# A change to a kernel

A Trainium2 kernel in raw Bass. Each change is traced through the code before it is run; then its result is given, and at the end why.

## The inputs

From the reference program:

~~~python
D_MODEL = 1024
BATCH = 1
SEQ = 256
DEPTH = 2
CHUNK = 64
N_A = DEPTH // 2
N_B = DEPTH - N_A
N_DENSE = (DEPTH + 1) // 2
N_MOE = DEPTH // 2
GMLP_CHUNK = 128
A_FFN = 6 * D_MODEL
A_HALF = A_FFN // 2
A_GROUPS = 8
A_GROUP_DIM = A_HALF // A_GROUPS
B_HEAD_DIM = 64
B_HEADS = D_MODEL // B_HEAD_DIM
Q_BLOCK = 128
D_FF = ((8 * D_MODEL // 3 + 255) // 256) * 256
N_EXPERTS = 8
TOP_K = 2
D_EXPERT = 7 * D_MODEL // 2
RMS_EPS = 1e-6
NEG_INF = -1e30
HEAD_DIM = 64
ROT_DIM = HEAD_DIM // 4
ROPE_THETA = 500000.0
DIL_GROUPS = ((128, 1), (512, 4), (2048, 16))
HEADS_PER_DIL_GROUP = 2
N_HEADS_A = len(DIL_GROUPS) * HEADS_PER_DIL_GROUP
N_HEADS_B = 6
N_HEADS_M = 4
MOBA_BLOCK = 256
MOBA_TOPK = 3
MOBA_Q_CHUNK = 32
N_MEM = 256
D_FF_2 = 4 * D_MODEL
N_BRANCH = 3
WIDTH_A = N_HEADS_A * HEAD_DIM
WIDTH_A_OUT = HEADS_PER_DIL_GROUP * HEAD_DIM
WIDTH_B = N_HEADS_B * HEAD_DIM
WIDTH_M = N_HEADS_M * HEAD_DIM
D_IN = 3 * WIDTH_A + 3 * WIDTH_B + WIDTH_M + N_BRANCH * D_MODEL
def setup_inputs(seed=0):
    out = dict(first_inputs(seed))
    for name, value in second_inputs(seed + 1).items():
        if name != "x":
            out[name + "_2"] = value
    return out
def setup_inputs(seed=0):
    import zlib
    import numpy as np
    out = dict(_drawn_inputs(seed))
    spreads = {}
    factors = {'a_v_norm_g': 3.173,
     'kv_norm_g': 8.0,
     'kv_b_f': 3.658,
     'k_norm_g': 3.925,
     'b_norm_g': 4.478,
     'q_norm_g': 8.0,
     'norm_mix_2': 3.945,
     'norm_mem_2': 8.0}
    for name, (base, spread) in spreads.items():
        noise = np.random.default_rng([zlib.crc32(name.encode()), seed]).standard_normal(out[name].shape)
        drawn = base * np.exp(spread * noise) if base else spread * noise
        out[name] = jnp.asarray(drawn.astype(out[name].dtype))
    for name, factor in factors.items():
        out[name] = (out[name] * factor).astype(out[name].dtype)
    return out
~~~

## The kernel

This version passes the check below. Parts that the changes do not touch are left out, as marked.

~~~python
import itertools
from contextlib import ExitStack
import concourse.bass as bass
from concourse import mybir
F32 = mybir.dt.float32
F32R = mybir.dt.float32r
BF16 = mybir.dt.bfloat16
I32 = mybir.dt.int32
U32 = mybir.dt.uint32
ALU = mybir.AluOpType
ACT = mybir.ActivationFunctionType
AX = mybir.AxisListType
P = 128
S = 256
NT = S // P
D = 1024
# ... lines 17 to 27 left out
HEADS = D // HD
N_EXP = 8
D_EXP = 3584
NS = D_EXP // BANK
SLOTS = P
# ... lines 33 to 41 left out
UNIT = 2048
# ... lines 43 to 57 left out
    two = lambda *k: [(*k, 0), (*k, 1)]
# ... lines 59 to 103 left out
    last = [None, None]
# ... lines 105 to 123 left out
NORMS = {k: n for n, k in enumerate(["A", "V", "F", "KV", "K", "Q", "M", "X", "Mem", "U"])}
LATE = {k: n for n, k in enumerate(["A", "F", "KV", "M", "X", "Mem", "U"])}
XRS = {k: n for n, k in enumerate(["O0", "Y0", "Y"])}
H_STAGE = {k: n for n, k in enumerate(["A", "F", "B", "X", "U"])}
# ... lines 128 to 133 left out
            keys += [("dn", g - 1, i) for i in range(2)]
    return keys + [("dn", N_STEP - 1, i) for i in range(2)]
EXPERT = expert_units()
# ... lines 137 to 143 stand in the diff
    out = []
    for t in range(NT):
        n = 8 // (t + 1)
# ... lines 147 to 185 left out
BESIDE1 = [[0, 1], [2], [3], [4], [6], [5], [7]]
AHEAD1 = [("bi", 2, 0), ("bi", 2, 1), ("bi", 2, 1), ("bi", 2, 1), ("bi", 3, 0), None, None]
# ... lines 188 to 194 stand in the diff
            return ctx.enter_context(nc.sbuf_tensor(name, shape, dt))
        def sem(name):
            return ctx.enter_context(nc.semaphore(name))
        def two_views(name, shape):
            offset = (nc.sbuf_base + 31) // 32 * 32
            rounded = sb(name + "_r", shape, F32R)
            return nc.alloc_sbuf_tensor_at(name, shape, F32, offset=offset), rounded
        raw = sb("raw", [P, RING, UNIT])
        w_hi = sb("w_hi", [P, RING, UNIT], F32R)
        w_lo = sb("w_lo", [P, RING, UNIT], F32R)
        h = sb("h", [P, NT, D])
        xr, xr_hi = two_views("xr", [P, NT, D])
        x_hi = sb("x_hi", [P, KC, S], F32R)
        x_lo = sb("x_lo", [P, KC, S], F32R)
        t_hi = sb("t_hi", [P, KC, S], F32R)
        t_lo = sb("t_lo", [P, KC, S], F32R)
        gu = sb("gu", [P, NT, BANK])
        pr = sb("pr", [P, NT, BANK])
        arena = sb("arena", [P, 6 * NT * D])
        qz, qzr = two_views("qz", [P, HEADS, S])
        kT, kTr = two_views("kT", [P, KC, S])
        cst = sb("cst", [P, N_CST])
        sml = sb("sml", [P, N_SML])
        identb = sb("identb", [P, P], BF16)
        maskb = sb("maskb", [P, N_MASK, P], BF16)
        wf2 = sb("wf2", [P, KC, 2 * HEADS], F32R)
        wr2 = wf2[:, :, 0:2 * N_EXP]
        ss = sb("ss", [P, NT])
        var = sb("var", [P, 2 * HEADS])
        sd = sb("sd", [P, 2 * HEADS])
        rs = sb("rs", [P, 2 * HEADS])
        rsn = sb("rsn", [P, len(LATE), NT])
        ssv = sb("ssv", [P, NT, NA])
        nmx = sb("nmx", [P, 2, 8])
        sums = sb("sums", [P, NT, HEADS])
# ... lines 230 to 235 stand in the diff
        iota8 = cst[:, C_IOTA:C_IOTA + N_EXP]
        ones = cst[:, C_ONES:C_ONES + P]
        ones2 = cst[:, C_ONES:C_ONES + S]
        mask_f = gu[:, :, :].rearrange("p t n -> p (t n)")[:, 0:N_MASK * P]
        def slab(n, width=NT * D, at=0):
            return arena[:, n * NT * D + at:n * NT * D + at + width]
        v_a = slab(0, NT * A_HALF).rearrange("p (t n) -> p t n", t=NT)
        gv_b = slab(3, A_HALF)
        wsT = slab(4, A_GROUPS * P, at=D).rearrange("p (g i) -> p g i", g=A_GROUPS)
        ws = slab(5, A_GROUPS * P).rearrange("p (g j) -> p g j", g=A_GROUPS)
        wsr = slab(5).rearrange("p (t g i) -> p t g i", t=NT, g=A_GROUPS)
        k_t = slab(0).rearrange("p (t n) -> p t n", t=NT)
        v_t = slab(1).rearrange("p (t n) -> p t n", t=NT)
        q_t = slab(2).rearrange("p (t n) -> p t n", t=NT)
        gate_t = slab(3).rearrange("p (t n) -> p t n", t=NT)
        sq_t = slab(4).rearrange("p (t n) -> p t n", t=NT)
        k_more = slab(5).rearrange("p (h n) -> p h n", h=KC)
        fz, fa, fe, ncum = [qz[:, i, :] for i in range(4)]
        wf = kT[:, 0, 0:KC * HEADS].rearrange("p (k n) -> p k n", k=KC)
        wr = kT[:, 1, 0:KC * N_EXP].rearrange("p (k n) -> p k n", k=KC)
        gq = slab(3, 1)
# ... lines 257 to 264 left out
        hg = slab(0).rearrange("p (t d) -> p t d", t=NT)
        gm_b = slab(1, D)
        lg = slab(1, NT * 8, at=D).rearrange("p (t n) -> p t n", t=NT)
        mx8 = slab(1, NT * 8, at=D + 16).rearrange("p (t n) -> p t n", t=NT)
        mi8 = slab(1, NT * 8, at=D + 32).bitcast(U32).rearrange("p (t n) -> p t n", t=NT)
        mif = slab(1, NT * 8, at=D + 48).rearrange("p (t n) -> p t n", t=NT)
        gw = slab(1, NT * 4, at=D + 64).rearrange("p (t n) -> p t n", t=NT)
        one1 = slab(1, NT * 8, at=D + 80).rearrange("p (t n) -> p t n", t=NT)
        chosen = slab(1, NT * 8, at=D + 96).rearrange("p (t n) -> p t n", t=NT)
        gate1 = slab(1, NT * 8, at=D + 112).rearrange("p (t n) -> p t n", t=NT)
        gate2 = slab(1, NT * 8, at=D + 128).rearrange("p (t n) -> p t n", t=NT)
        gates = slab(1, NT * 16, at=D + 144).rearrange("p (t n) -> p t n", t=NT)
        place = slab(1, NT * 16, at=D + 176).rearrange("p (t n) -> p t n", t=NT)
        most = slab(1, 2, at=D + 208)
        both_places = slab(1, NT * 8, at=D + 224).rearrange("p (t n) -> p t n", t=NT)
        first_place = slab(1, NT * 8, at=D + 240).rearrange("p (t n) -> p t n", t=NT)
        two_places = slab(1, NT * 2, at=D + 256).rearrange("p (t n) -> p t n", t=NT)
        in_last = slab(1, NT * 2, at=D + 260).rearrange("p (t n) -> p t n", t=NT)
# ... lines 283 to 289 stand in the diff
        gat = slab(3, NT * 3 * D).rearrange("p (t n) -> p t n", t=NT)
        rot = pr[:, :, :].rearrange("p t n -> p (t n)")[:, 0:768].rearrange("p (f g h r) -> p f g h r", f=4, g=2, h=12)
        gfin = slab(0, D)
        Y = ctx.enter_context(nc.psum_tensor("Y", [P, 4, BANK], F32))
# ... lines 294 to 304 left out
        def gathered(e):
            slot = e % 3
            if slot == 2:
                return t_hi[:, :, SLOTS:2 * SLOTS], t_lo[:, :, SLOTS:2 * SLOTS]
            tok = slice(slot * SLOTS, (slot + 1) * SLOTS)
# ... lines 310 to 312 left out
                return T[:, 3 - f, :]
            return Y[:, 3 - f % 2, :]
# ... lines 315 to 321 stand in the diff
            return 8 * m + 2 * f + half + 1
        def expert_tokens_no(e):
# ... lines 324 to 348 left out
        xr_split = sem("xr_split")
        s_mem = sem("s_mem")
        s_gfin = sem("s_gfin")
        s_zero = sem("s_zero")
# ... lines 353 to 371 left out
        h_done = sem("h_done")
# ... lines 373 to 430 left out
        e_disp = sem("e_disp")
        e_gath = sem("e_gath")
# ... lines 433 to 441 left out
        e_yhi = sem("e_yhi")
        y_zero = sem("y_zero")
# ... lines 444 to 449 stand in the diff
        y_added = sem("y_added")
        e_half = sem("e_half")
# ... lines 452 to 487 left out
        def h_no(stage, t, l=None):
            n = H_STAGE[stage] * NT + t + 1
            return n if l is None else l * (2 * NT) + n
# ... lines 491 to 511 left out
        def late(key, t):
            return rsn[:, LATE[key], t:t + 1]
# ... lines 514 to 548 left out
        def _(sp):
# ... lines 550 to 561 left out
            sp.sem_inc(e_lo, E_RAW)
            npass = sp.alloc_register("npass")
            with sp.Fori(0, npass) as ps:
                base = sp.snap(ps * N_EU)
# ... lines 566 to 573 left out
            units = sp.snap(passes * N_EU + (E_RAW - RING + 1))
            for l in range(DEPTH):
                for u in range(N_FIRST, N_FIRST + N_LAYER):
                    if l == 0 and u < N_FIRST + RING:
                        sp.wait_ge(e_lo, units + (u - N_FIRST))
                    if u == N_FIRST + RING:
                        sp.wait_ge(h_done, h_no("X", 1, l))
                        sp.dma_start(memr, mem.rearrange("b (t p) d -> p (b t) d", p=P)).then_inc(s_mem, 16)
                    sp.wait_ge(lo_ready, l * N_LAYER + (u + 1 - RING))
                    sp.dma_start(raw[:, unit_slot(u), :], w_layer[l, u - N_FIRST]).then_inc(loaded[unit_slot(u)], 16)
# ... lines 584 to 591 left out
        def _(pool):
# ... lines 593 to 597 left out
                pool.dma_start(gv_b[:, cols], gv_d[cols].partition_broadcast(P)).then_inc(s_gv[c], 16)
            pool.dma_start(mask_f, masks_d).then_inc(s_mask, 16)
            pool.dma_start(cst[:, P:N_CST], cst_d[:, P:N_CST]).then_inc(s_rest, 16)
# ... lines 601 to 606 stand in the diff
            pool.wait_ge(pv_done, item_no(N_I1 - 1))
            pool.dma_start(gm_b, gm_d.partition_broadcast(P)).then_inc(s_gm, 16)
            pool.wait_ge(s_gm, 16)
            for t in range(NT):
                pool.wait_ge(h_done, h_no("B", t))
                pool.tensor_tensor(hg[:, t, :], h[:, t, :], gm_b, ALU.mult).then_inc(hg_ready, 1)
            pool.wait_ge(hg_ready, NT)
            pool.memset(gm_b[0:1, :], 0.0).then_inc(y_zero, 1)
# ... lines 615 to 629 stand in the diff
            pool.memset(qz[:, :, :], 0.0).then_inc(s_zero, 1)
            for l in range(DEPTH):
                if l == DEPTH - 1:
                    pool.wait_ge(pv_done, item_no(N_I2 - 1, l))
                    pool.dma_start(gfin, gfin_d.partition_broadcast(P)).then_inc(s_gfin, 16)
                for t in range(NT):
                    pool.wait_ge(branch, pj_no(2, t, l))
                    pool.tensor_tensor(xr[:, t, :], gat[:, t, 0:D], gat[:, t, 2 * D:3 * D], ALU.add).then_inc(two_sums, 1)
            pool.wait_ge(s_gfin, 16)
            pool.wait_ge(h_done, h_no("X", 1, DEPTH))
            pool.tensor_tensor(gu[:, 0, :], h[:, 1, 0:BANK], gfin[:, 0:BANK], ALU.mult).then_inc(gated_half, 1)
        @block.scalar
        def _(act):
# ... lines 643 to 661 left out
            def split_rows(name, dest, gain, l=None, groups=4, start=0):
                for g in range(start, groups):
# ... lines 664 to 666 left out
                    if gain is None:
                        last = act.activation(dest[:, k0:k0 + 4, tok], T[:, b, :].rearrange("p (k n) -> p k n", k=4), ACT.Copy)
                    else:
                        for i in range(4):
                            last = act.activation(dest[:, k0 + i, tok], T[:, b, i * P:(i + 1) * P], ACT.Copy,
# ... lines 672 to 738 left out
            def split_o0(dest, l=None):
                for g in range(2):
                    act.wait_ge(o0_scaled, half_no(g, l))
                    act.activation(dest[:, chunks_of(g, l), 0:P], turned_rows(0, g, l), ACT.Copy).then_inc(o0_hi, 1)
# ... lines 743 to 746 left out
            def split_o1(dest, g, l=None):
                act.wait_ge(o1_scaled, half_no(g, l))
                act.activation(dest[:, chunks_of(g, l), P:S], turned_rows(1, g, l), ACT.Copy).then_inc(o1_hi, 1)
# ... lines 750 to 774 left out
            act.dma_start(ident, cst_d[:, C_ID:C_ID + P]).then_inc(s_const, 16)
# ... lines 776 to 790 left out
            root("A", NT)
            for c in range(NA):
                evac(("av", c), lambda t: v_a[:, t, c * BANK:(c + 1) * BANK], ACT.Gelu, pair(c), "A")
# ... lines 794 to 801 left out
            mlp("au", "ad", NA, 4, 2, ACT.Gelu, "A", beside=spatial)
# ... lines 803 to 808 left out
            def evac_part(key, banks):
                name, c = key
# ... lines 811 to 816 stand in the diff
            evac_part(QKVG[1], pair(1))
            act.wait_ge(f_z, 1)
# ... lines 819 to 824 left out
            def odd_heads(name, dest, g, gain):
                act.wait_ge(t_filled, filled((name, g)))
                act.activation(dest(g, 1), turned_heads(name, g, 1), ACT.Copy, scale=gain[HD:P, :]).then_inc(odd_done, 1)
# ... lines 828 to 843 left out
            def beside1(i):
                if i in (-1, 2):
                    evac_part(*{-1: (QKVG[5], pair(0)), 2: (QKVG[6], side)}[i])
                if i == 4:
                    act.wait_ge(bi_tile0, 1)
                    act.activation(gate_t[:, 0, BANK:2 * BANK], side[0], ACT.Sigmoid,
                                   scale=late("KV", 0)).then_inc(gate_tile0, 1)
# ... lines 851 to 855 left out
            act.activation(gate_t[:, 1, BANK:2 * BANK], side[1], ACT.Sigmoid, scale=late("KV", 1)).then_inc(proj_out, 1)
# ... lines 857 to 866 left out
            for t in range(NT):
                act.wait_ge(hg_ready, t + 1)
                act.activation(xr_hi[:, t, :], hg[:, t, :], ACT.Copy, scale=late("M", t)).then_inc(xr_rounded, 1)
# ... lines 870 to 872 left out
            act.activation(gw[:, :, 3:4], gw[:, :, 0:1], ACT.Sigmoid).then_inc(r_exp, 1)
            act.activation(sd[:, 10:11], ones[:, 0:1], ACT.Silu)
            act.wait_ge(unit_used, N_FIRST)
            act.sem_inc(e_used, RING)
            def gather_hi(m, f, half, n):
                act.wait_ge(e_gath, n)
                dest = gathered(2 * m + half)[0]
                act.activation(dest[:, 2 * f:2 * f + 2, :], turned_gather(m, f, half), ACT.Copy).then_inc(e_ghi, 1)
            def output(e):
                if e == 0:
                    act.wait_ge(y_added, ps + 1)
# ... lines 884 to 890 left out
                act.dma_start(y_rows[at:at + SLOTS, :], y_sb).then_inc(y_out, 16)
# ... lines 892 to 963 left out
            for l in range(DEPTH):
# ... lines 965 to 990 left out
                act.wait_ge(s_zero, 2)
# ... lines 992 to 1024 left out
        def _(dve):
# ... lines 1026 to 1031 left out
            def lo(u, l=None):
                s = unit_slot(u)
                dve.wait_ge(hi_ready, u + 1 if l is None else l * N_LAYER + (u + 1))
                dve.tensor_tensor(w_lo[:, s, :], raw[:, s, :], w_hi[:, s, :].bitcast(F32), ALU.subtract).then_inc(lo_ready, 1)
# ... lines 1036 to 1048 left out
            def row_factors(key, l=None):
                dve.tensor_scalar(var[:, 0:NT], ss[:, 0:NT], 1.0 / D, EPS, ALU.mult, ALU.add).then_inc(n_var, 1)
# ... lines 1051 to 1080 left out
            def split_o0(hi_d, lo_d, l=None):
# ... lines 1082 to 1085 left out
                for g in range(2):
                    dve.wait_ge(o0_hi, half_no(g, l))
                    k = chunks_of(g, l)
                    dve.tensor_tensor(lo_d[:, k, 0:P], turned_rows(0, g, l), hi_d[:, k, 0:P].bitcast(F32),
                                      ALU.subtract).then_inc(o0_done, 1)
# ... lines 1091 to 1101 left out
            def split_o1(hi_d, lo_d, g, l=None):
                dve.wait_ge(o1_hi, half_no(g, l))
                k = chunks_of(g, l)
                dve.tensor_tensor(lo_d[:, k, P:S], turned_rows(1, g, l), hi_d[:, k, P:S].bitcast(F32),
                                  ALU.subtract).then_inc(o1_done, 1)
# ... lines 1107 to 1133 left out
            def mlp_unturned(l):
# ... lines 1135 to 1139 left out
                for c in range(1, NU):
# ... lines 1141 to 1160 left out
                    for p in range(2):
                        dve.wait_ge(m_hi, unturned(c, p, l))
                        cols = hidden_columns(c % 2, p)
                        dve.tensor_tensor(t_lo[:, cols, :].rearrange("p k n -> p (k n)"), pr[:, p, :],
                                          t_hi[:, cols, :].rearrange("p k n -> p (k n)").bitcast(F32),
                                          ALU.subtract).then_inc(m_lo, 1)
                ahead(("md", NU - 2, 1), l)
            def split_hidden(key, chunks, l=None):
                buf = key[1] % 2
                for b in range(chunks // 2):
# ... lines 1171 to 1173 left out
                    dve.tensor_tensor(t_lo[:, sl, :].rearrange("p k n -> p (k n)"), T[:, T_BANK[k], :],
                                      t_hi[:, sl, :].rearrange("p k n -> p (k n)").bitcast(F32),
                                      ALU.subtract).then_inc(t_done, 1)
            def add_and_split(before, key, after, name, gain, l=None):
                ahead(before, l)
                dve.wait_ge(y_tile, sums_no(key[0], l))
                add_tile(0).then_inc(h_done, 1)
                split_rows(name, x_hi, x_lo, gain, l, groups=2)
                dve.wait_ge(unit_used, used(key, l))
                add_tile(1).then_inc(h_done, 1)
# ... lines 1184 to 1191 left out
            def after_h(stage, l=None):
                dve.wait_ge(h_done, h_no(stage, NT - 1, l))
# ... lines 1194 to 1227 left out
            for kc in range(KC):
                u, q = kc // 4, kc % 4
                dve.wait_ge(na_hi, kc + 1)
                dve.scalar_tensor_tensor(x_lo[:, kc, :], T[:, kc % 2, q // 2 * S:(q // 2 + 1) * S],
                                         sml[:, G_A + kc:G_A + kc + 1], x_hi[:, kc, :].bitcast(F32),
                                         ALU.mult, ALU.subtract).then_inc(na_lo if q < 2 else t_done, 1)
                dve.wait_ge(*((part_hi, 3 * u + q + 1) if q < 3 else (hi_ready, u + 1)))
                dve.tensor_tensor(w_lo[:, u, quarter(q)], raw[:, u, quarter(q)], w_hi[:, u, quarter(q)].bitcast(F32),
                                  ALU.subtract).then_inc(part_lo if q < 3 else lo_ready, 1)
# ... lines 1237 to 1264 left out
            dve.tensor_copy(identb[:, :], ident).then_inc(s_bf, 1)
# ... lines 1266 to 1269 left out
            dve.tensor_scalar(var[:, 0:NT], ss[:, :], 1.0 / A_HALF, EPS, ALU.mult, ALU.add).then_inc(n_var, 1)
# ... lines 1271 to 1275 left out
            for j in range(0, NT * A_GROUPS, 2):
                t, g = j // A_GROUPS, j % A_GROUPS
                dve.wait_ge(t_filled, filled(("sp", j)))
                dve.tensor_scalar(v_a[:, t, g * A_GD:(g + 1) * A_GD], spatial_bank(j),
                                  sml[:, G_BT + g:G_BT + g + 1], None, ALU.add).then_inc(sp_v, 1)
            dve.wait_ge(sp_v, A_GROUPS * NT // 2)
            dve.wait_ge(sp_a, A_GROUPS * NT // 2)
            dve.sem_inc(t_done, NT * A_GROUPS)
# ... lines 1284 to 1299 left out
            dve.tensor_tensor(wf2[:, :, HEADS:2 * HEADS], wf, wf2[:, :, 0:HEADS].bitcast(F32),
                              ALU.subtract).then_inc(f_wf, 1)
            def head_norm(rows, key, after):
# ... lines 1303 to 1307 left out
                dve.tensor_scalar(var[:, :], var[:, :], 1.0 / HD, EPS, ALU.mult, ALU.add).then_inc(n_var, 1)
# ... lines 1309 to 1330 left out
            dve.tensor_tensor(wr2[:, :, N_EXP:2 * N_EXP], wr, wr2[:, :, 0:N_EXP].bitcast(F32),
                              ALU.subtract).then_inc(r_wr, 1)
            dve.wait_ge(f_e, 1)
            dve.tensor_scalar(fa[0:HEADS, :], fe[0:HEADS, :], 1.0, None, ALU.add).then_inc(f_z, 1)
# ... lines 1335 to 1338 left out
            dve.tensor_tensor_scan(ncum[0:HEADS, :], ones2[0:HEADS, :], fa[0:HEADS, :], 0.0, ALU.mult, ALU.subtract).then_inc(ncum_ready, 1)
            def even_heads(name, dest, g, gain):
                dve.wait_ge(t_filled, filled((name, g)))
                dve.tensor_scalar(dest(g, 0), turned_heads(name, g, 0), gain[0:HD, :], None, ALU.mult).then_inc(t_done, 1)
# ... lines 1343 to 1364 left out
            def lo_part(u, n):
                s = unit_slot(u)
                half = slice(n * UNIT // 2, (n + 1) * UNIT // 2)
# ... lines 1368 to 1397 left out
            add_tile(0).then_inc(h_done, 1)
            def squares(t):
                dve.wait_ge(h_done, h_no("B", t))
# ... lines 1401 to 1405 left out
            add_tile(1).then_inc(h_done, 1)
# ... lines 1407 to 1411 left out
            dve.wait_ge(rs_ready, rs_no("M"))
# ... lines 1413 to 1428 left out
            for t in range(NT):
                last = dve.scalar_tensor_tensor(gw[:, t, 0:1], mx8[:, t, 1:2], mx8[:, t, 0:1], late("M", t),
                                                ALU.subtract, ALU.mult)
            last.then_inc(r_diff, 1)
            def dispatch(m):
                for t in range(NT):
                    for half in range(2):
                        e = 2 * m + half
                        last = dve.tensor_scalar(disp[m % 2][:, t, half * SLOTS:(half + 1) * SLOTS], iota,
                                                 place[:, t, e:e + 1], None, ALU.is_equal)
                last.then_inc(e_disp, 1)
            def row_remainder(t):
                dve.wait_ge(xr_rounded, t + 1)
                dve.scalar_tensor_tensor(xr_lo[:, t, :], hg[:, t, :], late("M", t), xr_hi[:, t, :].bitcast(F32),
                                         ALU.mult, ALU.subtract).then_inc(xr_split, 1)
# ... lines 1444 to 1446 left out
            order(dve.scalar_tensor_tensor(place[:, :, 0:N_EXP], U[:, :, 16:16 + N_EXP], 1.0, chosen, ALU.add, ALU.mult))
            order(dve.tensor_scalar(place[:, :, 0:N_EXP], place[:, :, 0:N_EXP], -1.0, None, ALU.add))
            dispatch(0)
            row_remainder(1)
            order(dve.tensor_reduce(most[:, 0:1], U[:, 0, 32:32 + N_EXP], AX.X, ALU.max))
            order(dve.tensor_scalar(most[:, 1:2], most[:, 0:1], SLOTS + 0.5, 1.0, ALU.is_gt, ALU.add))
            dve.tensor_copy(npass_i[:, :], most[:, 1:2]).then_inc(r_done, 1)
            def gate_table(g0):
                dve.wait_ge(r_exp, 1)
                for t in range(NT):
                    dve.tensor_scalar(gate1[:, t, :], iota8, mif[:, t, 0:1], gw[:, t, 2:3], ALU.is_equal, ALU.mult)
                    last = dve.tensor_scalar(gate2[:, t, :], iota8, mif[:, t, 1:2], gw[:, t, 3:4], ALU.is_equal, ALU.mult)
                last.then_inc(g_step, 1)
                dve.wait_ge(g_step, g0 + 1)
                dve.tensor_tensor(gates[:, :, 0:N_EXP], gate1, gate2, ALU.add).then_inc(g_step, 1)
                dve.wait_ge(g_step, g0 + 2)
            def gather_lo(m, f, half, n):
                dve.wait_ge(e_ghi, n)
                rounded, dest = gathered(2 * m + half)
                k = slice(2 * f, 2 * f + 2)
                dve.tensor_tensor(dest[:, k, :], turned_gather(m, f, half), rounded[:, k, :].bitcast(F32),
                                  ALU.subtract).then_inc(e_glo, 1)
            def add_gated(e, j, bank):
                hs = h[:, j // 2, j % 2 * BANK:(j % 2 + 1) * BANK]
                return dve.scalar_tensor_tensor(hs, bank, gates[:, j // 2, e:e + 1], hs, ALU.mult, ALU.add)
            passed = [0]
            def in_pass(ins):
# ... lines 1474 to 1502 stand in the diff
                places = place[:, :, 0:N_EXP]
                dve.tensor_scalar(places, places, -float(SLOTS), None, ALU.add).then_inc(e_pass, 1)
                dve.wait_ge(e_pass, ps + 1)
                dispatch(0)
            dve.sem_inc(y_added, 1)
            npass = dve.alloc_register("npass")
            with dve.Fori(0, npass) as ps:
                back0 = dve.snap(ps * (16 * 2 * NT))
                y_step0 = dve.snap(ps * Y_STEPS)
                base = dve.snap(ps * N_EU)
                step0 = dve.snap(ps * N_STEP)
                gath0 = dve.snap(ps * (4 * N_EXP))
                k = 0
                def e_lo_next():
# ... lines 1517 to 1519 left out
                    dve.tensor_tensor(w_lo[:, s, :], e_raw(k), w_hi[:, s, :].bitcast(F32), ALU.subtract).then_inc(e_lo, 1)
# ... lines 1521 to 1531 left out
                        gather_lo(0, f, 1, gath0 + gathered_no(0, f, 1))
                for g in range(N_STEP):
# ... lines 1534 to 1541 stand in the diff
                    if g == 1:
                        e_ahead(EU["up", 1, 1])
                        second_expert((2,))
# ... lines 1545 to 1549 left out
                    if e == N_EXP - 1 and (s, 0) in add_places:
                        add_row(add_places.index((s, 0)))
# ... lines 1552 to 1556 left out
                    sl = slice(4 * (g % 2), 4 * (g % 2) + 4)
                    dve.tensor_tensor(t_lo[:, sl, 0:SLOTS], T[:, g % 2, :].rearrange("p (k n) -> p k n", k=4),
                                      t_hi[:, sl, 0:SLOTS].bitcast(F32), ALU.subtract).then_inc(e_tlo, 1)
# ... lines 1560 to 1565 stand in the diff
                        dve.wait_ge(r_done, 1)
                        dve.reg_load(npass, npass_i[0:1, 0:1])
                        passes = dve.value_load(npass_i[0:1, 0:1], min_val=1, max_val=2)
                    if e == N_EXP - 1 and (s, 1) in add_places:
                        add_row(add_places.index((s, 1)))
                    if (e, s) == (N_EXP - 1, turn_step):
                        dve.wait_ge(e_turn, ps + 1)
                        dve.tensor_copy(comb, Y[:, 2, 0:S]).then_inc(e_comb, 1)
                    for f in FILLS[s] if e % 2 == 1 and e + 1 < N_EXP else ():
                        m = (e + 1) // 2
                        for half in range(2):
                            gather_lo(m, f, half, gath0 + gathered_no(m, f, 1))
                    if g == N_STEP - 2:
                        dve.wait_ge(e_comb, ps + 2)
# ... lines 1580 to 1582 left out
            for b in range(2):
                c = slice(b * BANK, (b + 1) * BANK)
                dve.wait_ge(e_last_hi, b + 1)
                dve.tensor_tensor(ye_lo[:, c], Y[:, b, :], ye_hi[:, c].bitcast(F32), ALU.subtract).then_inc(e_last, 1)
            for l in range(DEPTH):
# ... lines 1588 to 1601 left out
                add_last(0).then_inc(h_done, 1)
                if l == 0:
                    add_last(1).then_inc(h_done, 1)
                split_rows("nX", x_hi, x_lo, layer_gain(l, 0), l, groups=2)
                if l > 0:
                    dve.wait_ge(unit_used, l * N_LAYER + N_FIRST)
                    add_last(1).then_inc(h_done, 1)
# ... lines 1609 to 1640 left out
                dve.wait_ge(s_zero, 2)
# ... lines 1642 to 1685 left out
                def all_branches(t):
# ... lines 1687 to 1689 left out
                    dve.tensor_tensor(xr[:, t, :], xr[:, t, :], gat[:, t, D:2 * D], ALU.add).then_inc(xr_ready, 1)
# ... lines 1691 to 1702 left out
                for n, signal in enumerate((wo_half, lo_ready)):
                    half = slice(n * UNIT // 2, (n + 1) * UNIT // 2)
                    dve.tensor_tensor(w_lo[:, s, half], raw[:, s, half], w_hi[:, s, half].bitcast(F32),
                                      ALU.subtract).then_inc(signal, 1)
# ... lines 1707 to 1714 left out
            add_tile(0).then_inc(h_done, 1)
            dve.wait_ge(h_done, h_no("X", 0, DEPTH))
            order(dve.scalar_tensor_tensor(xr[:, 0, :], h[:, 0, :], 1.0, h[:, 0, :], ALU.mult, ALU.mult, accum_out=ss[:, 0:1]))
            dve.tensor_scalar(var[:, 0:1], ss[:, 0:1], 1.0 / D, EPS, ALU.mult, ALU.add).then_inc(n_var, 1)
# ... lines 1719 to 1722 left out
            for n in range(2):
# ... lines 1724 to 1728 left out
                dve.tensor_tensor(h[:, 1, c], h[:, 1, c], Y[:, NT + n, :], ALU.add).then_inc(h_done, 1)
                dve.wait_ge(h_done, h_no("X", 1, DEPTH) + n)
# ... lines 1731 to 1734 left out
            dve.scalar_tensor_tensor(var[:, 1:2], ss[:, 1:2], 1.0 / D, ss[:, 0:1], ALU.mult, ALU.add).then_inc(n_var, 1)
# ... lines 1736 to 1741 left out
        def _(pe):
# ... lines 1743 to 1769 left out
            def h_tile(stage, l=None):
                return lambda t: pe.wait_ge(h_done, h_no(stage, t, l))
# ... lines 1772 to 1999 left out
            def softmax(items, value, beside, l=None):
                def logits(i):
# ... lines 2002 to 2008 left out
                    def add(n, width, rows, keys, last):
# ... lines 2010 to 2172 left out
            pe.wait_ge(s_zero, 1)
# ... lines 2174 to 2202 left out
            pe.wait_ge(xr_split, 1)
            def gather(m, f):
                for i in range(2):
                    bank = gather_bank(m, f)[:, i * 2 * SLOTS:(i + 1) * 2 * SLOTS]
                    c = slice((2 * f + i) * P, (2 * f + i + 1) * P)
                    for t in range(NT):
                        pe.matmul(bank, xr_hi[:, t, c], disp[m % 2][:, t, :], start=t == 0, stop=False)
                        if (m, f, i, t) == (0, 0, 0, 1):
                            keep_warm(2, U[:, 1, :])
# ... lines 2212 to 2217 stand in the diff
                pe.matmul(bank, comb[:, t * P:(t + 1) * P], ye_hi[:, c], start=True, stop=False)
# ... lines 2219 to 2225 stand in the diff
                gath0 = pe.snap(ps * (4 * N_EXP))
                pe.wait_ge(e_disp, disp0 + 1)
                pe.wait_ge(e_comb, ps + 1)
                for f in range(4):
                    gather(0, f)
# ... lines 2231 to 2248 left out
                def e_down(g, units):
# ... lines 2250 to 2253 left out
                    for i in units:
# ... lines 2255 to 2257 left out
                        for q in range(2):
                            c = 4 * (g % 2) + 2 * i + q
                            for n in range(2):
                                w = slice(q * D + n * BANK, q * D + (n + 1) * BANK)
                                last = products(Y[:, n, :], t_hi[:, c, 0:SLOTS], t_lo[:, c, 0:SLOTS], w_hi[:, r, w], w_lo[:, r, w],
                                                s == 0 and i == 0 and q == 0, s == NS - 1 and i == 1 and q == 1)
                        last.then_inc(e_used, 1)
                def e_down_last():
                    g = N_STEP - 1
                    pe.wait_ge(e_tlo, step0 + N_STEP)
                    for i in range(2):
# ... lines 2269 to 2271 left out
                        for n in range(2):
                            for q in range(2):
                                c = 4 * (g % 2) + 2 * i + q
                                w = slice(q * D + n * BANK, q * D + (n + 1) * BANK)
                                last = products(Y[:, n, :], t_hi[:, c, 0:SLOTS], t_lo[:, c, 0:SLOTS], w_hi[:, r, w], w_lo[:, r, w],
# ... lines 2277 to 2280 left out
                for g in range(N_STEP):
                    e, s = g // NS, g % NS
                    e_up(g)
# ... lines 2284 to 2289 stand in the diff
                        last.then_inc(e_turn, 1)
# ... lines 2291 to 2300 stand in the diff
                    for q in range(4):
                        last = pe.transpose(T[:, g % 2, q * P:(q + 1) * P], pr[:, 0, q * P:(q + 1) * P], ident)
# ... lines 2303 to 2316 left out
            for l in range(DEPTH):
# ... lines 2318 to 2370 left out
                y_rows = lambda t, l=l: pe.wait_ge(xr_ready, xr_no(("Y0", "Y")[t], l))
# ... lines 2372 to 2456 left out
def kernel(**inputs):
# ... lines 2458 to 2463 left out
    for at, name in ((G_A, "a_norm_g"), (G_F, "f_norm_g"), (G_KV, "kv_norm_g"), (G_B, "b_norm_g"), (G_M, "m_norm_g")):
# ... lines 2465 to 2475 left out
    arrays = {"x": a["x"], "mem": a["mem_2"], "cst": cst, "masks": masks, "sml": sml, "gv": a["a_v_norm_g"].reshape(-1), "gm": a["m_norm_g"].reshape(-1),
              "gfin": a["norm_final_2"], "a_w_spatial": a["a_w_spatial"],
              "kv_f": np.ascontiguousarray(a["kv_w"][:, 2 * D:]), "m_w_router": a["m_w_router"],
              "w_first": first, "w_expert": expert, "w_layer": layer}
    nc = bacc.Bacc("TRN2", target_bir_lowering=False, num_devices=1)
    args, feeds = [], {}
    for name, v in arrays.items():
        feeds[f"in_{name}"] = v
# ... lines 2484 to 2488 stand in the diff
~~~

## The check

Each version is built for the chip and then run in the instruction-level simulator with its race detector on. The run must end, and the outputs must be finite and agree with the reference within bounds. A version can fail by a data race, a semaphore race, a deadlock, NaN or inf, wrong values, a read of memory that it has not written, or a refusal by the build. The simulator fills memory that was never written with NaN and refuses most reads of bytes that still belong to an earlier tile.

## Change 1, to the kernel above

~~~diff
--- before.py
+++ after.py
@@ -137,7 +137,7 @@
 N_EU = len(EXPERT)
 EU = {k: n for n, k in enumerate(EXPERT)}
 assert N_EU % RING == 0 and N_EU % E_RAW == 0
-Y_STEPS = 9
+Y_STEPS = 14
 FILLS = [(), (), (), (0,), (1,), (2, 3), ()]
 CAUSAL, NEAR, D4, D4OFF, D16, D16OFF = range(N_MASK)
 def items_first():
@@ -188,7 +188,7 @@
 BESIDE2 = [[6, 7], [8, 9], [10, 11], [12, 13], [14, 15], [16, 17], [18, 19], [20], [21]]
 N_I1, N_I2 = len(ITEMS1), len(ITEMS2)
 def program(nc, x, mem, cst_d, masks_d, sml_d, gv_d, gm_d, gfin_d, a_w_spatial, kv_f, m_w_router, w_first, w_expert,
-            w_layer, y_rows, out):
+            w_layer, y_rows, x_rows, out):
     ctx = ExitStack()
     with ctx:
         def sb(name, shape, dt=F32):
@@ -230,6 +230,7 @@
         rsum = sb("rsum", [P, NT, HEADS])
         npass_i = sb("npass_i", [P, 1], I32)
         y_at = sb("y_at", [P, 2 * NT], I32)
+        x_at = sb("x_at", [P, 2 * NT], I32)
         ident = cst[:, C_ID:C_ID + P]
         tri = cst[:, C_TRI:C_TRI + P]
         iota = cst[:, C_IOTA:C_IOTA + P]
@@ -283,7 +284,7 @@
         served = slab(1, NT * 2, at=D + 264).rearrange("p (t n) -> p t n", t=NT)
         row_of = slab(1, NT * 2, at=D + 268).rearrange("p (t n) -> p t n", t=NT)
         y_sb = qz[:, 5:9, :].rearrange("p k n -> p (k n)")
-        y_got = [slab(0, D), slab(0, D, at=D), slab(1, D), qz[:, 9:13, :].rearrange("p k n -> p (k n)")]
+        rows_in = [slab(1, D), qz[:, 9:13, :].rearrange("p k n -> p (k n)")]
         qkv = slab(0, NT * 3 * D).rearrange("p (t n) -> p t n", t=NT)
         km = qkv[:, :, NQ * BANK:NQ * BANK + 2 * W_M]
         memr = slab(3).rearrange("p (t n) -> p t n", t=NT)
@@ -315,7 +316,7 @@
         def turned_gather(m, f, half):
             return gather_bank(m, f).rearrange("p (i c) -> p i c", i=2)[:, :, half * SLOTS:(half + 1) * SLOTS]
         turn_step = 3
-        add_places = [(3, 0), (4, 0), (4, 1), (5, 0)]
+        add_places = [(2, 1), (3, 0), (4, 1), (5, 0)]
         def gathered_no(m, f, half):
             if m == 0:
                 return 8 - f if half else f + 1
@@ -444,6 +445,14 @@
         y_cleared = sem("y_cleared")
         y_out = sem("y_out")
         y_index = sem("y_index")
+        y_taken = sem("y_taken")
+        x_cleared = sem("x_cleared")
+        x_zero = sem("x_zero")
+        x_scaled = sem("x_scaled")
+        x_index = sem("x_index")
+        x_found = sem("x_found")
+        x_out = sem("x_out")
+        x_in = sem("x_in")
         y_found = sem("y_found")
         y_step = sem("y_step")
         y_back = sem("y_back")
@@ -601,6 +610,12 @@
             pool.dma_start(wf, kv_f.rearrange("(kc p) n -> p kc n", p=P)).then_inc(s_wf, 16)
             pool.dma_start(wr, m_w_router[0].rearrange("(kc p) n -> p kc n", p=P)).then_inc(s_wr, 16)
             pool.memset(qz[HD:HD + 1, :, :], 1.0).then_inc(s_zero, 1)
+            pool.wait_ge(h_done, h_no("A", 1))
+            pool.memset(slab(0, D), 0.0).then_inc(x_zero, 1)
+            pool.wait_ge(x_zero, 1)
+            for e in range(N_EXP):
+                pool.dma_start(x_rows[e * SLOTS:(e + 1) * SLOTS, :], slab(0, D)).then_inc(x_cleared, 16)
+                pool.wait_ge(x_cleared, 16 * (e + 1))
             pool.wait_ge(ncum_ready, 1)
             pool.dma_start(kT[HD:HD + 1, :, :], ncum[0:KC, :]).then_inc(s_ncum, 16)
             pool.dma_start(k_more[HD:HD + 1, :, :], ncum[KC:HEADS, :]).then_inc(s_ncum, 16)
@@ -615,15 +630,38 @@
             pool.wait_ge(y_zero, 1)
             pool.dma_start(y_rows[N_EXP * SLOTS:N_EXP * SLOTS + 1, :], gm_b[0:1, :]).then_inc(y_cleared, 16)
             pool.wait_ge(y_cleared, 16)
+            pool.wait_ge(xr_split, NT)
+            for t in range(NT):
+                pool.tensor_scalar(hg[:, t, :], hg[:, t, :], late("M", t), None, ALU.mult).then_inc(x_scaled, 1)
+            pool.wait_ge(x_scaled, NT)
             npass = pool.alloc_register("npass")
             with pool.Fori(0, npass) as ps:
                 written = pool.snap(ps * (16 * N_EXP))
+                scattered = pool.snap(ps * (16 * 2 * NT))
+                turned = pool.snap(ps * (2 * N_EXP))
+                pool.wait_ge(x_index, ps + 1)
+                pool.sem_inc(x_found, 1)
+                for n in range(2 * NT):
+                    pool.indirect_dma_start(x_rows[:, :], bass.IndirectOffsetOnAxis(x_at[:, n:n + 1].bitcast(U32), 0),
+                                            hg[:, n // 2, :], None).then_inc(x_out, 16)
+                pool.wait_ge(x_out, scattered + 16 * 2 * NT)
+                pool.wait_ge(y_added, ps + 1)
+                for m in range(1, N_EXP // 2):
+                    if m > 1:
+                        pool.wait_ge(e_gath, turned + 4 * m)
+                    for half in range(2):
+                        at = (2 * m + half) * SLOTS
+                        pool.dma_start(rows_in[half], x_rows[at:at + SLOTS, :]).then_inc(x_in, 16)
+                pool.wait_ge(e_gath, turned + 2 * N_EXP)
                 pool.wait_ge(y_index, ps + 1)
                 pool.wait_ge(y_out, written + 16 * N_EXP)
-                pool.sem_inc(y_found, 1)
-                for n in range(2 * NT):
-                    pool.indirect_dma_start(y_got[n], None, y_rows[:, :], bass.IndirectOffsetOnAxis(
-                        y_at[:, n:n + 1].bitcast(U32), 0)).then_inc(y_back, 16)
+                for n in range(2):
+                    if n == 1:
+                        pool.wait_ge(y_taken, ps + 1)
+                    pool.sem_inc(y_found, 1)
+                    for t in range(NT):
+                        pool.indirect_dma_start(rows_in[t], None, y_rows[:, :], bass.IndirectOffsetOnAxis(
+                            y_at[:, 2 * t + n:2 * t + n + 1].bitcast(U32), 0)).then_inc(y_back, 16)
                 pool.wait_ge(r_done, 1)
                 pool.reg_load(npass, npass_i[0:1, 0:1])
             pool.wait_ge(h_done, h_no("X", 1, 0))
@@ -811,6 +849,7 @@
                 dest = {"kv": (k_t, v_t), "bi": (q_t, gate_t)}[name][c // 2]
                 evac(key, lambda t: dest[:, t, c % 2 * BANK:(c % 2 + 1) * BANK],
                      ACT.Sigmoid if name == "bi" and c >= 2 else ACT.Copy, banks, "KV")
+            act.wait_ge(x_cleared, 16 * N_EXP)
             evac_part(QKVG[0], pair(0))
             ahead(("kv", 1, 0))
             split_rows("nB", t_hi, gains(G_B), groups=2)
@@ -1474,29 +1513,34 @@
                 passed[0] += 1
                 ins.then_inc(y_step, 1)
                 dve.wait_ge(y_step, y_step0 + passed[0])
-            def find_rows():
+            def table_rows(places, dest):
+                dve.tensor_scalar(served, places, -0.5, None, ALU.is_gt)
+                in_pass(dve.scalar_tensor_tensor(row_of, mif[:, :, 0:2], float(SLOTS), places, ALU.mult, ALU.add))
+                in_pass(dve.scalar_tensor_tensor(served, places, SLOTS - 0.5, served, ALU.is_gt, ALU.subtract))
+                in_pass(dve.scalar_tensor_tensor(row_of, row_of, float(-N_EXP * SLOTS), served, ALU.add, ALU.mult))
+                in_pass(dve.tensor_scalar(row_of, row_of, -1.0, float(N_EXP * SLOTS), ALU.mult, ALU.add))
+                return dve.tensor_copy(dest[:, :], row_of.rearrange("p t n -> p (t n)"))
+            def find_places():
                 places = place[:, :, 0:N_EXP]
                 dve.tensor_tensor(both_places, chosen, places, ALU.mult)
                 in_pass(dve.tensor_tensor(first_place, one1, places, ALU.mult))
                 dve.tensor_reduce(two_places[:, :, 0], first_place, AX.X, ALU.add)
-                dve.tensor_scalar(in_last, mif[:, :, 0:2], float(N_EXP - 1), float(SLOTS), ALU.is_equal, ALU.mult)
                 in_pass(dve.tensor_reduce(two_places[:, :, 1], both_places, AX.X, ALU.add))
                 in_pass(dve.tensor_tensor(two_places[:, :, 1], two_places[:, :, 1], two_places[:, :, 0], ALU.subtract))
-                in_pass(dve.tensor_tensor(two_places, two_places, in_last, ALU.add))
-                dve.tensor_scalar(served, two_places, -0.5, None, ALU.is_gt)
-                in_pass(dve.scalar_tensor_tensor(row_of, mif[:, :, 0:2], float(SLOTS), two_places, ALU.mult, ALU.add))
-                in_pass(dve.scalar_tensor_tensor(served, two_places, SLOTS - 0.5, served, ALU.is_gt, ALU.subtract))
-                in_pass(dve.scalar_tensor_tensor(row_of, row_of, float(-N_EXP * SLOTS), served, ALU.add, ALU.mult))
-                in_pass(dve.tensor_scalar(row_of, row_of, -1.0, float(N_EXP * SLOTS), ALU.mult, ALU.add))
-                dve.tensor_copy(y_at[:, :], row_of.rearrange("p t n -> p (t n)")).then_inc(y_index, 1)
+                table_rows(two_places, x_at).then_inc(x_index, 1)
+            def find_rows():
+                in_pass(dve.tensor_scalar(in_last, mif[:, :, 0:2], float(N_EXP - 1), float(SLOTS), ALU.is_equal, ALU.mult))
+                in_pass(dve.tensor_tensor(in_last, two_places, in_last, ALU.add))
+                table_rows(in_last, y_at).then_inc(y_index, 1)
             def add_row(i):
                 n, t = i // NT, i % NT
-                if i == 0:
-                    dve.wait_ge(y_back, back0 + 16 * 2 * NT)
-                last = dve.scalar_tensor_tensor(h[:, t, :], y_got[2 * t + n], gw[:, t, 2 + n:3 + n], h[:, t, :],
+                if t == 0:
+                    dve.wait_ge(y_back, back0 + 16 * NT * (n + 1))
+                last = dve.scalar_tensor_tensor(h[:, t, :], rows_in[t], gw[:, t, 2 + n:3 + n], h[:, t, :],
                                                 ALU.mult, ALU.add)
                 if (n, t) == (0, NT - 1):
                     in_pass(last)
+                    dve.sem_inc(y_taken, 1)
                 if (n, t) == (1, NT - 1):
                     last.then_inc(y_added, 1)
             def next_pass():
@@ -1534,8 +1578,8 @@
                     e, s = g // NS, g % NS
                     if s == 1 and e >= 1:
                         e_ahead(EU["up", g, 0])
-                    if s == 0 and e % 2 == 1 and e + 1 < N_EXP:
-                        dispatch((e + 1) // 2)
+                    if (e, s) == (N_EXP - 3, 0):
+                        dispatch(N_EXP // 2 - 1)
                     if g == 0:
                         e_ahead(EU["up", 0, 2])
                         second_expert((3,))
@@ -1560,6 +1604,8 @@
                     if g == 2:
                         second_expert((1, 0))
                         gate_table(ps * 2)
+                    if (e, s) == (0, 5):
+                        find_places()
                     if (e, s) == (N_EXP - 2, 3):
                         find_rows()
                     if g == NS - 1:
@@ -2212,6 +2258,12 @@
                             pe.wait_ge(xr_split, NT)
                         last = pe.matmul(bank, xr_lo[:, t, c], disp[m % 2][:, t, :], start=False, stop=t == NT - 1)
                 last.then_inc(e_gath, 1)
+            def turn_gathered(m, f):
+                for i in range(2):
+                    for half in range(2):
+                        c = slice((2 * f + i) * P, (2 * f + i + 1) * P)
+                        last = pe.transpose(turned_gather(m, f, half)[:, i, :], rows_in[half][:, c], ident)
+                last.then_inc(e_gath, 1)
             def put_back(j, bank):
                 t, n = j // 2, j % 2
                 c = slice(n * BANK, (n + 1) * BANK)
@@ -2219,7 +2271,8 @@
                 pe.matmul(bank, comb[:, t * P:(t + 1) * P], ye_lo[:, c], start=False, stop=True).then_inc(e_scat, 1)
             npass = pe.alloc_register("npass")
             with pe.Fori(0, npass) as ps:
-                disp0 = pe.snap(ps * (N_EXP // 2))
+                disp0 = pe.snap(ps * 2)
+                in0 = pe.snap(ps * (16 * (N_EXP - 2)))
                 n0 = pe.snap(ps * N_EXP)
                 base = pe.snap(ps * N_EU)
                 step0 = pe.snap(ps * N_STEP)
@@ -2284,6 +2337,7 @@
                     if g >= 1:
                         e_down(g - 1, (0,))
                     if (e, s) == (N_EXP - 1, turn_step):
+                        pe.wait_ge(e_disp, disp0 + 2)
                         for t in range(NT):
                             c = slice(e % 2 * SLOTS, (e % 2 + 1) * SLOTS)
                             last = pe.transpose(Y[:, 2, t * P:(t + 1) * P], disp[e // 2 % 2][:, t, c].bitcast(F32), ident)
@@ -2291,10 +2345,10 @@
                     for f in FILLS[s] if e % 2 == 1 and e + 1 < N_EXP else ():
                         m = (e + 1) // 2
                         if f == 0:
-                            pe.wait_ge(e_disp, disp0 + (m + 1))
+                            pe.wait_ge(x_in, in0 + 32 * m)
                         elif f >= 2:
                             pe.wait_ge(e_glo, gath0 + gathered_no(m, f - 2, 1))
-                        gather(m, f)
+                        turn_gathered(m, f)
                     if g < 2:
                         pe.wait_ge(e_glo, gath0 + gathered_no(0, 3 - g, 1))
                     pe.wait_ge(e_hid, step0 + (g + 1))
@@ -2484,5 +2538,6 @@
         args.append(nc.dram_tensor(f"in_{name}", v.shape, mybir.dt.from_np(v.dtype), kind="ExternalInput").ap())
     out = nc.dram_tensor("out", (1, S, D), F32, kind="ExternalOutput").ap()
     y_rows = nc.dram_tensor("y_rows", (N_EXP * SLOTS + 1, D), F32).ap()
-    program(nc, *args, y_rows, out)
+    x_rows = nc.dram_tensor("x_rows", (N_EXP * SLOTS + 1, D), F32).ap()
+    program(nc, *args, y_rows, x_rows, out)
     return run_bass_kernel_spmd(nc, [feeds], core_ids=[0]).results[0]["out"]
~~~

### Trace

1. The hunks in order.
- `Y_STEPS` goes from 9 to 14.
- New argument `x_rows` (DRAM, 1025 rows) and new tile `x_at`.
- `y_got` (four buffers) becomes `rows_in` = `slab(1, D)` and `qz[:, 9:13, :]`.
- `add_places` starts at (2, 1); eight new semaphores.
- Pool zeroes `slab(0, D)` and copies it to `x_rows` eight times (`x_zero`, `x_cleared`).
- Pool scales `hg`, scatters it by `x_at`, loads `rows_in` (`x_in`), and gathers `y_rows` in two rounds (`y_taken`).
- ACT waits on `x_cleared` before writing `k_t`.
- DVE splits `find_rows` into `table_rows`, `find_places`, `find_rows`; `add_row` reads `rows_in[t]`.
- DVE dispatches only m = 0 and m = 3; `find_places` runs at (0, 5).
- PE gains `turn_gathered`, `disp0 = ps * 2`, `in0 = ps * 96`, a wait `e_disp >= disp0 + 2`, and `x_in` replaces `e_disp` in the fills.

2. `Y_STEPS`. `table_rows` holds 4 `in_pass` calls. `find_places` has 3 + 4 = 7, `find_rows` 2 + 4 = 6, `add_row` 1. The total is 14. The old code had 8 + 1 = 9, which equals the old constant, so the counting method holds.

3. Zeroing `slab(0, D)`. These bytes belong to `v_a` (6144 wide, slabs 0 to 2). The memset follows `h_done >= h_no("A", 1)` = 2, which is after the A mlp is added into `h`. The next writer is `k_t` through `evac_part(QKVG[0], pair(0))`, now behind `x_cleared >= 128`. Each `x_cleared` wait has one DMA in flight: 16, 32, up to 128. Could it deadlock? Pool needs only `h_done` 2, and the F stage that ACT runs before its wait does not need pool. Any uses of slab 0 during stage F would lie in left-out lines.

4. Scaling `hg` in place. Its readers are ACT (`xr_hi`) and `row_remainder`, which waits `xr_rounded >= t + 1` and increments `xr_split`. Pool waits `xr_split >= NT`, so both readers have finished. `x_scaled >= 2` precedes the scatter. The operands are SBUF with a pointer scalar, legal on GpSimd. `hg` is slab 0, which the old `y_got[0:2]` overwrote; `rows_in` no longer touches it, so `hg` survives into pass 1.

5. The scatter and row 1024. In `table_rows`, `served` becomes (p > 127.5) − (p > −0.5): −1 for 0 ≤ p ≤ 127, else 0. Then `row_of` is e·128 + p when served and 1024 otherwise. Do destination indices repeat? With 256 tokens, 2 choices and 8 experts the mean load is 64. If no expert exceeds 128, there is one pass and all 512 indices are distinct. If one does, `npass` is 2, and in pass 1 (places minus 128) most tokens map to row 1024 in all four DMAs, which are issued with no wait between them. The Trainium skill, page "DMA: Bandwidth & Descriptors", states that repeated indices leave one writer's data and that nothing orders DMAs across engines. Row 1024 of `x_rows` is never read, since the loads cover rows 128 to 1023. The unordered write pair remains, and it depends on the routing. Even in one pass, the four scatters name the whole `x_rows[:, :]` as destination; how the detector sizes that footprint is not printed.

6. Unserved slots. In pass 0 they hold zeros from step 3; in pass 1 they hold stale finite rows, whose results nobody indexes. `slab(1, D)` is `gm_b`, last read by the `y_cleared` DMA, which pool waits for.

7. The count of `e_gath`. `gather` and `turn_gathered` each increment once per (m, f): 4 × 4 = 16 per pass, which matches `turned = ps * 16`. `gathered_no` totals 32 per pass (`gath0 = ps * 32`) and serves `e_glo`, which has two halves. For m = 2 pool waits `e_gath >= 8`, meaning m = 0 and m = 1 are done; for m = 3 it waits 12; before the y gathers it waits 16. The overwrites of `rows_in` are therefore ordered after PE's transposes.

8. The count of `x_in`. The values are 32 after m = 1, 64 after m = 2, 96 after m = 3, and `in0` = 96 per pass. Could an m = 2 increment meet the wait for 32? The m = 2 loads wait for `e_gath` 8, which PE reaches only after passing that wait. Both in-flight DMAs are waited at their full sum, so the count is unambiguous.

9. The y gathers. Round 0 brings `y_back` to 32 and `add_row(0)` waits `back0 + 32`. Round 1 is issued after `y_taken >= ps + 1`. That signal is a `sem_inc`, a sequencer instruction, but it follows `in_pass(last)`, which waits for completion of the t = 1 read; the t = 0 read precedes it on DVE's in-order queue. The column `2 * t + n` matches the `(t n)` layout, and `gw[:, t, 2 + n]` matches the choice. In the next pass the m = 1 loads wait `y_added >= ps + 1`, given by the last `add_row`.

10. Deadlock at (2, 1)? `add_row(0)` at g = 51 needs `y_out >= 128` per pass. That count is unchanged, and the old code waited on it before step (3, 0). Expert 7's output is handled after the loop, so the eight increments must arise earlier; the lines placing `output(e)` are left out. Expert 6's last `e_down` runs at g = 49, before DVE blocks late in g = 51, and needs nothing from DVE beyond g = 49 or 50.

11. Rewriting `x_at` and `served`. In pass 1, `find_places` writes `x_at` after DVE has run `gather_lo` for m ≥ 1, which chains back through `e_ghi`, `e_gath`, `x_in` and pool's `x_out` wait. The unsignalled write of `served` is followed by an `in_pass` wait before its read, and the earlier `x_at` copy read `row_of` many waits before.

12. `disp`. `dispatch(3)` at e = 5 writes `disp[1]`, read by PE at (7, 3) as `disp[7 // 2 % 2]` = `disp[1]` behind `e_disp >= disp0 + 2`. PE's waits run 1, 2 in pass 0 and 3, 4 in pass 1. `disp[0]` is rewritten by `next_pass` long after `gather(0, f)`.

13. `turn_gathered`. The output `turned_gather(m, f, half)[:, i, :]` is 128 fp32 columns inside one bank, features on partitions, the layout `gather` produced. Four overwriting transposes in one bank accumulate nothing. The value is `hg · late("M")`, equal to hi plus lo of the old path.

14. Weighing. Counts, layouts and waits close. The riskiest new access is the group of four scatters into `x_rows`: ordered against the clears by `x_cleared` and against the loads by `pool.wait_ge(x_out, scattered + 16 * 2 * NT)`, but mutually overlapping on row 1024 whenever a token is unserved. That needs an expert with twice the mean load, which is possible but not certain. No fault is certain on every schedule, so a pass is expected, with a race on row 1024 as the main alternative.

Verdict before the run: it passes the check (chance of passing: 60 in 100).

### Result

The version failed with a data race.

~~~text
RaceCondition: Serialization hazard (Pool instruction with Q7 core 0 writing SBUF partitions 64-79 then Pool instruction with Q7 core 4 writing SBUF partitions 64-79): the earlier instruction is Pool instruction #16 and engine Pool is only synchronized with Pool instructions through #4 when the current instruction issues; two Q7 cores both reading, or both writing, the same 16 SBUF partitions at the same time can corrupt data and hang the Pool engine (seen on trn2 hardware). Make the Pool engine wait for the earlier instruction's completion before it issues the current one.
Earlier instruction:
I-1895 :  PL Memset out=[dt.float32@qz_50_set+262144:[[4096, 1], [1, 4096]]] mode=Const constant=1065353216  update:S[s_zero]++1
Current instruction:
I-1897 :  PL Memset wait:S[h_done]>=2 out=[dt.float32@arena_set:[[12288, 128], [1, 1024]]] mode=Const constant=0  update:S[x_zero]++1
~~~

## Trying a fix

The message names two Pool memsets. The earlier, I-1895 (Pool instruction #16), is `pool.memset(qz[HD:HD + 1, :, :], 1.0)`: it starts at partition 64, so Q7 core 0 writes partitions 64-79. The current one, I-1897, is the added `pool.memset(slab(0, D), 0.0)` over 128 partitions, where core 4 writes 64-79. Its only new wait is `h_done >= 2`, which leaves Pool synchronized with itself through #4 only. Before the change, `ncum_ready`, later waits and DMAs stood before the next Pool compute instruction. A repair can make Pool wait for completion of the `qz` memset, which its own `s_zero` increment signals. Waiting for 1 immediately before the new memset does that; the second `s_zero` increment comes much later. The other printed Pool compute operands start at partition 0.

~~~diff
--- before.py
+++ after.py
@@ -612,4 +612,5 @@
             pool.memset(qz[HD:HD + 1, :, :], 1.0).then_inc(s_zero, 1)
             pool.wait_ge(h_done, h_no("A", 1))
+            pool.wait_ge(s_zero, 1)
             pool.memset(slab(0, D), 0.0).then_inc(x_zero, 1)
             pool.wait_ge(x_zero, 1)
~~~

The wait makes Pool see the finished `qz` memset before core 4 can start on partitions 64-79. It adds no increment, and the increment to 1 is issued earlier on the same queue, so no deadlock or changed count follows. The fault may have hidden another: the four scatters name all of `x_rows` and are issued with no wait between them, so a write race there remains possible. That is the main weight against passing. Chance of passing: 57 in 100.

The patched version passed the check.

The pass confirms that waiting for the `qz` memset ends the reported hazard. The patch cures the fault: `s_zero` rises to 1 only when that memset completes. It gives up only the overlap of the two memsets, and the change stays whole. The pass does not show that repeated scatter writes to row 1024 are harmless, nor whether a second pass ran; the patched version was not run on a chip.

## Why change 1 failed

The deciding rule comes from the message: two Q7 cores must not write the same 16 partitions at once, even in different tensors. The Trainium skill, page "GPSIMD Engine Reference", agrees that consecutive Pool instructions are no barrier between cores. In the earlier kernel the next printed Pool compute instruction, the `hg` product, stood behind `pv_done`, likely ordered through `pe.wait_ge(s_zero, 1)`. The message reports harm seen on trn2 (this pair was not run on a chip).

The trace in hindsight. Step 3 examined the new memset only through its bytes: "The memset follows `h_done >= h_no("A", 1)` = 2". It checked `v_a`, `k_t` and `x_cleared`, but never the Pool compute instruction printed directly above. It assumed without checking that disjoint tensors on one queue need no order.

Step 14's "No fault is certain on every schedule" is therefore false, since the wait is missing whatever the routing. Its "Counts, layouts and waits close" is false for the waits in the same way. The recounted numbers hold: 14 `in_pass` calls, 16 `e_gath` and 96 `x_in` per pass. Step 5's "the loads cover rows 128 to 1023" is wrong: `at = (2 * m + half) * SLOTS` starts at m = 1, so the loads cover rows 256 to 1023. Its conclusion that row 1024 is never read still holds.

The trace's main suspicion, repeated scatter writes to row 1024 of `x_rows`, was not the reported fault. The patched version keeps those scatter lines.

To carry over. When a Pool compute instruction is added, look at every earlier Pool compute instruction whose completion Pool has not yet waited for, even if it touches another tensor. Compare their reads with each other and their writes with each other. If these share partitions but the operands start at different partitions (a sign, inferred from the cores the message names, that different cores serve them), check that Pool waits, directly or through a chain of waits, for the earlier one's completion.
